# A change to a kernel

A Trainium2 kernel in raw Bass. Each change is traced through the code before it is run; then its result is given, and at the end why.

## The inputs

From the reference program:

~~~python
D_MODEL = 1024
BATCH = 1
SEQ = 512
DEPTH = 1
GRID_W = 64
CTX_LEN = 256
NA_HEADS = 8
NA_HEAD_DIM = 64
NA_WIN_ROWS = 8
NA_WIN_COLS = 16
GLA_HEADS = 4
GLA_DK = 64
GLA_DV = 128
GLA_GATE_RANK = 16
GLA_GATE_TAU = 16.0
GLA_LOG_ALPHA_MIN = -1.0
GLA_CHUNK = 64
ROPE_THETA = 10000.0
D_FF = ((8 * D_MODEL + 3 * 256 - 1) // (3 * 256)) * 256
N_MOD = 6
NORM_EPS = 1e-6
NEG_INF = -1e30
NA_WIDTH = NA_HEADS * NA_HEAD_DIM
GLA_QK_WIDTH = GLA_HEADS * GLA_DK
GLA_V_WIDTH = GLA_HEADS * GLA_DV
IN_SPLITS = (NA_WIDTH, NA_WIDTH, NA_WIDTH, GLA_QK_WIDTH, GLA_QK_WIDTH, GLA_V_WIDTH, GLA_V_WIDTH,
             2 * GLA_GATE_RANK, D_MODEL, D_MODEL)
IN_OFFSETS = tuple(int(o) for o in np.cumsum(IN_SPLITS)[:-1])
D_IN = sum(IN_SPLITS)
DEPTH_2 = 2
MLA_HEADS = 8
MLA_NOPE = 64
MLA_ROPE = 32
MLA_V = 64
MLA_Q_RANK = 256
MLA_KV_RANK = 128
Q_BLOCK = 128
CONV_CH = 512
CONV_WIDTH = 31
RET_HEADS = 4
RET_DK = 128
RET_DV = 256
RET_CHUNK = 128
N_BRANCH = 3
ROPE_BASE = 10000.0
def setup_inputs(seed=0):
    out = dict(first_inputs(seed))
    for name, value in second_inputs(seed + 1).items():
        if name != "x":
            out[name + "_2"] = value
    return out
def setup_inputs(seed=0):
    import zlib
    import numpy as np
    out = dict(_drawn_inputs(seed))
    spreads = {}
    factors = {'na_q_norm_g': 8.0,
     'na_k_norm_g': 8.0,
     'na_rpb': 5.838,
     'gla_norm_g': 4.972,
     'ln_ffn_post_2': 3.261,
     'mla_q_norm_2': 8.0,
     'mla_kv_norm_2': 8.0,
     'conv_ln_g_2': 11.345,
     'conv_ln_b_2': 11.568,
     'ret_gn_g_2': 13.002}
    for name, (base, spread) in spreads.items():
        noise = np.random.default_rng([zlib.crc32(name.encode()), seed]).standard_normal(out[name].shape)
        drawn = base * np.exp(spread * noise) if base else spread * noise
        out[name] = __import__('jax').numpy.asarray(drawn.astype(out[name].dtype))
    for name, factor in factors.items():
        out[name] = (out[name] * factor).astype(out[name].dtype)
    return out
~~~

## The kernel

This version passes the check below. Parts that the changes do not touch are left out, as marked.

~~~python
from contextlib import ExitStack
import numpy as np
import concourse.bass as bass
from concourse import mybir
F32 = mybir.dt.float32
F32R = mybir.dt.float32r
I32 = mybir.dt.int32
ACT = mybir.ActivationFunctionType
ALU = mybir.AluOpType
AX = mybir.AxisListType.X
T = 512
# ... lines 12 to 19 stand in the diff
MSC = float(96 ** -0.5)
RSC = float(128 ** -0.5)
ROUND = 12582912.0
C1 = 6.28125
C2 = float(np.floor((2 * np.pi - C1) * 2.0**20) / 2.0**20)
C3 = float(2 * np.pi - C1 - C2)
PI_IN = 3.1415925
# ... lines 27 to 41 left out
class Signal:
    def __init__(self, sem, at):
        self.sem, self.n, self.at = sem, 0, at
    def up(self, *names):
        self.n += 1
        for name in names:
            self.at[name] = (self.sem, self.n)
        return self.sem, 1
    def last(self):
        return self.sem, self.n
class Hand:
    def __init__(self, e):
        self.e, self.seen = e, {}
    def wait_ge(self, sem, value):
        if sem is not None and self.seen.get(id(sem), 0) < value:
# ... lines 57 to 59 left out
    def then_inc(self, sem, n):
        return self
# ... lines 62 to 67 left out
    def activation(self, *a, **k):
        return self
    def tensor_tensor(self, *a, **k):
        return self
# ... lines 72 to 85 left out
class Homes:
    def __init__(self, n):
        self.free, self.left, self.place, self.over = list(range(n)), {}, {}, {}
    def take(self, name):
        assert name not in self.place, name
        i = self.free.pop(0)
        self.place[name], self.over[name] = i, self.left.get(i, ())
        return name
    def give(self, name, *over):
        self.left[self.place[name]] = over
        self.free.append(self.place[name])
def weave(main, sides, every):
    sides = [s for s in sides]
    n = 0
    for _ in main:
        n += 1
        if n % every == 0:
            sides = [s for s in sides if next(s, "end") != "end"]
    for _ in range(100000):
        sides = [s for s in sides if next(s, "end") != "end"]
        if not sides:
            return
    raise ValueError("a side waits for what is never planned")
class Plan:
    def __init__(self):
        self.steps, self.order = [], []
        self.pages, self.mb, self.sbk = Homes(NPAGE), Homes(4), Homes(4)
        self.loaded = self.split = 0
        self.made = set()
    def step(self, *what):
        self.steps.append(what)
    def w_load(self, b):
        if b < NB and b == self.loaded:
            self.loaded += 1
            self.step("w_load", b)
    def w_split(self, b):
        if b < NB and b == self.split:
            self.split += 1
            self.step("w_split", b)
            self.w_load(b + NR)
    def w_next(self, key):
        s = len(self.order)
        self.order.append(key)
        if s % 8 == 0:
            self.w_split(s // 8 + NH - 1)
        return s
    def linear(self, name, m, kts, groups, every=2):
        for i, k in enumerate(kts):
            s = self.w_next((name, m, k))
            self.step("mm", s, tuple((o, xs[i], None, 0) for o, xs in groups), i == 0, i == len(kts) - 1)
            if i % every == every - 1:
                yield
    def proj(self, name, m, xs, ctx=None, k0=0, bks=None):
        bks = bks or self.mb
        groups = [(bks.take(("o", name, m)), xs)]
        if ctx is not None:
            groups.append((bks.take(("oc", name, m)), ctx))
        yield from self.linear(name, m, range(k0, k0 + len(xs)), groups)
        return groups[0][0]
    def wide(self, items, xs, ctx):
        outs = []
        for name, m in items:
            outs.append([self.mb.take(("o", name, m)), self.mb.take(("oc", name, m))])
        for k in range(8):
            for (name, m), (o, oc) in zip(items, outs):
# ... lines 151 to 180 stand in the diff
        self.step("halves", x, src, made, lane)
        self.pages.give(src, (*x, "hi"), (*x, "lo"))
        return x
    def drop(self, xs, *over):
        for x in xs:
            self.pages.give((*x, "hi"), *over)
            self.pages.give((*x, "lo"), *over)
    def room(self, n):
        for _ in range(1000):
            if len(self.pages.free) >= n:
# ... lines 191 to 199 left out
class Squares:
    def __init__(self, p, tag, width=T, half=None):
        self.p, self.tag, self.w, self.n, self.tail = p, tag, width, 0, None
        self.r, self.c0 = ("r", tag), 0
        if half is not None:
            self.tag, self.w, self.c0 = (tag, half), T // 2, T // 2 * half
    def add(self, src, c0, need, scale=1.0, last=False):
        p, i = self.p, self.n
        p.pages.take(("q", self.tag, i))
        p.step("square", self.tag, i, src, c0, self.w, need, scale)
        if last:
            self.tail = i
            return
        self.n += 1
        if i:
            p.step("square_add", self.tag, i, self.w)
            p.pages.give(("q", self.tag, i), ("qa", self.tag, i))
    def product(self, mat, bks, warm=False):
# ... lines 218 to 223 left out
        if self.tail is not None:
# ... lines 225 to 239 left out
    def rstd(self, n, mat, bks, early=False, warm=False):
        if not early:
            self.product(mat, bks, warm)
        self.rstd_act(n, bks)
        return self.rstd_dve()
    def rstd_steps(self, n, mat, bks):
        self.product(mat, bks)
        self.rstd_act(n, bks)
        yield
        yield
        return self.rstd_dve()
def pause(n):
    for _ in range(n):
        yield
def chain(*gens):
    for g in gens:
        yield from g
def run(gen):
    for _ in gen:
        pass
def yield_from(gen):
    while True:
        try:
            next(gen)
        except StopIteration as end:
            return end.value
def late_feeds(late, norm):
    first = norm(0)
# ... lines 268 to 275 stand in the diff
    proj = p.proj
    step("load_fixed", "prm")
    step("load_fixed", "ccol")
    step("load_fixed", "cst")
    def mod_load(i):
        pages.take(("wmod", i))
        step("load_wmod", i)
    for k in range(8):
        mod_load(k)
    for k in range(8):
        pages.take(("X", k))
# ... lines 287 to 302 left out
    sqx, sqc = Squares(p, "x"), Squares(p, "ctx", TC)
    for k in range(8):
        sqx.add(("X", k), 0, ("X", k))
# ... lines 306 to 315 left out
    def mod_columns(half, part):
        c = 2 * part + half
        mb.take(("modt", c))
        step("mod_columns", c, half, part)
# ... lines 320 to 322 left out
    sqx.product("ones", sbk)
    mod_rows(2)
    mod_columns(0, 0)
    sqc.product("ones", sbk)
    rx = sqx.rstd(1024, "ones", sbk, True)
    mod_rows(1)
    mod_columns(0, 1)
    rc = sqc.rstd(1024, "ones", sbk, True)
    mod_rows(3)
    mod_columns(1, 0)
    for b in range(3):
        p.w_split(b)
# ... lines 335 to 343 left out
    pages.give(rx, ("hs", 7))
# ... lines 345 to 347 left out
    def evict(dst, bank, width=512, bks=mb):
# ... lines 349 to 393 left out
    def side_gla():
        yield from p.ready("z")
        for m in range(2):
# ... lines 397 to 414 left out
            for dr in range(2):
# ... lines 416 to 424 left out
                yield from pause(3)
# ... lines 426 to 429 left out
            for dr in range(2):
                g = (m, dr)
                yield from pause(0 if dr else 3)
# ... lines 433 to 477 left out
        for i in range(6):
            if i < 4:
                sqs[i] = Squares(p, ("og", i))
                sqs[i].add(("og_raw", i), 0, ("og_raw", i))
                yield from pause(2)
            if 1 <= i < 5:
                yield from sqs[i - 1].rstd_steps(128, "ones", sbk)
# ... lines 485 to 494 left out
    def side_na_norm():
        for m in range(4):
            for tag, width in (("kn", 512), ("knc", 256), ("qn", 512)):
                yield from p.ready(("raw", tag, m))
                sq = Squares(p, (tag, m), width)
                sq.add(("raw", tag, m), 0, ("raw", tag, m))
                yield from pause(2)
                r = yield from sq.rstd_steps(64, "bones", sbk)
# ... lines 503 to 536 left out
    def attention(kind, jobs, ready, before, after, middle=lambda job: None):
# ... lines 538 to 563 left out
    def bias_load(h, hf):
        if h < 8 and (h, hf) not in pages_bias:
            pages_bias.add((h, hf))
            pages.take(("bias", h, hf))
            step("load_bias", h, hf)
# ... lines 569 to 638 left out
    weave(chain(main_gla(), main_og(), main_na(), free_context(), main_gates1()),
          [chain(side_gla(), side_na()), side_na_norm(), side_mod()], 1)
    p.drop(H, ("o", "w_mb", 7))
    def branch_one(key, w, gates, M):
        xs = [(key, m) for m in range(4)]
        for m in range(8):
            yield from proj(w, m, xs)
# ... lines 646 to 648 left out
            if M is not None:
                step("gate_add", ("w_mb", m), g)
                pages.give(g, ("ga", g))
                M.append(p.halves(("M", m), ("w_mb", m), ("ga", g)))
        p.drop(xs, ("o", w, 7))
    M = []
    run(p.ready("mod"))
    run(branch_one("o_gla", "w_branch_gla", "w_mb", None))
    run(branch_one("o_na", "w_branch_na", "w_ma", M))
    H2 = [("H2", k) for k in range(8)]
# ... lines 659 to 671 stand in the diff
                if t == 0:
                    pages.take(("H2", k, "hi"))
                    pages.take(("H2", k, "lo"))
                step("h2_hi", k, t)
# ... lines 676 to 682 stand in the diff
    p.drop(M, ("oh", "w_out", 7, 1))
# ... lines 684 to 696 stand in the diff
                    yield from proj("ffn_up" + sfx, j, xs, bks=bks)
                s, og, ou = ("fs", sfx, j), ("o", "ffn_gate" + sfx, j), ("o", "ffn_up" + sfx, j)
                pages.take(s)
                step("ffn_act" if rs is None else "ffn_act_scaled", s, og, ou, rs and rs.r)
                bks.give(og, ("fg", s))
                bks.give(ou, ("fu", s))
                hs.append(p.halves(("fh", sfx, j), s, ("fd", s)))
            if hf == 1:
                p.drop(xs, ("o", "ffn_up" + sfx, FT - 1))
                if rs is not None:
                    pages.give(rs.r, ("fd", ("fs", sfx, FT - 1)))
                return hs
            for m in range(8):
                mb.take(("od", sfx, m))
                yield from p.linear("ffn_down" + sfx, m, range(FH), [(("od", sfx, m), hs)])
# ... lines 712 to 718 stand in the diff
            self.gain, self.ver = gain, ver
            self.xs, self.r = [("in", gain, m) for m in range(8)], ("r", ("in", gain))
        def hi(self, m, t):
            if t == 0:
                pages.take(("in", self.gain, m, "hi"))
                pages.take(("in", self.gain, m, "lo"))
            pages.take(("q", (("in", self.gain), t), m))
            step("in_hi", self.gain, m, t, (*self.ver, m, t))
            if m > 0:
                self.lo(m - 1, t)
            if m == 7:
                self.lo(7, t)
        def lo(self, m, t):
            step("in_lo", self.gain, m, t)
            if m > 0:
# ... lines 734 to 744 stand in the diff
        step("x_add", o, m, 24, old, ("X2a", m), None)
# ... lines 746 to 753 stand in the diff
        step("load_tabA")
        yield from pause(6)
        pages.take(("posf",))
        step("pos_float")
        pages.give(("posi",), ("posf",))
        yield
        for key in ("m", "r"):
# ... lines 761 to 767 left out
    def main_ffn1():
        hs = yield from main_ffn("", H2, out_x, feeds2)
        yield from down_late("", hs, out_x_half)
    weave(main_ffn1(), [side_tables()], 4)
    def layer(l, rs, feeds):
        L = str(l)
        X = rs.xs
        def scaled(dst, bank, bks=mb):
            pages.take(dst)
            step("scaled", dst, bank, rs.r)
            bks.give(bank, dst)
        def tanh_scaled(dst, bank, bks=mb):
            pages.take(dst)
# ... lines 781 to 788 stand in the diff
            scaled(("kpe_raw", l), ("o", "w_kpe" + L, 0))
            pages.take(("kpe", l))
            pages.take(("rq", ("kpe", l)))
            step("rope_kpe", l)
            pages.give(("rq", ("kpe", l)), ("kpe", l))
            pages.give(("kpe_raw", l), ("kpe", l))
            for name in ("cosr", "sinr"):
                pages.take((name, l))
            step("rope_scaled", l, rs.r)
            made.add(("down", l))
        def side_mla():
            yield from p.ready(("down", l))
            s1, s2 = Squares(p, ("kv", l)), Squares(p, ("cq", l))
# ... lines 802 to 805 left out
            r = yield from s1.rstd_steps(128, "ones", sbk)
# ... lines 807 to 810 left out
            r = yield from s2.rstd_steps(256, "ones", sbk)
# ... lines 812 to 817 left out
            yield from pause(3)
# ... lines 819 to 870 left out
            for _ in attention("mla", jobs, lambda job: job[1] // 2 in live, lambda job: None, after):
                next(mk, None)
# ... lines 873 to 875 left out
        def main_conv():
            for m in range(4):
                bks = sbk if m == 0 else mb
                yield from proj("w_cg" + L, m, X, bks=bks)
                tanh_scaled(("ca", l, m), ("o", "w_cg" + L, m), bks)
                yield from proj("w_ca" + L, m, X, bks=bks)
                pages.take(("cap", l, m))
                step("scaled", ("cap", l, m), ("o", "w_ca" + L, m), rs.r)
# ... lines 884 to 887 left out
        def taps(m):
            yield from p.ready(("ca", l, m))
            pages.take(("conv", l, m))
            for n, j in enumerate([15] + [i for i in range(31) if i != 15]):
# ... lines 892 to 903 left out
        def side_conv_norm():
# ... lines 905 to 909 left out
            sq = Squares(p, ("conv", l))
            for m in range(4):
                sq.add(("conv", l, m), 0, ("cc", l, m))
            yield
            yield
            r = yield from sq.rstd_steps(512, "ones", sbk)
# ... lines 916 to 922 left out
        def main_ret(h):
            yield from p.room(17)
            vs = []
            for i in range(2):
                yield from proj("w_rv" + L, 2 * h + i, X)
                scaled(("rvf", l, h, i), ("o", "w_rv" + L, 2 * h + i))
            for i, nm in enumerate(("rk", "rq")):
                yield from proj("w_" + nm + L, h, X)
# ... lines 931 to 939 left out
            for i in range(2):
                yield from proj("w_rg" + L, 2 * h + i, X)
                o = ("o", "w_rg" + L, 2 * h + i)
                pages.take(("rgp", l, h, i))
                step("scaled", ("rgp", l, h, i), o, rs.r)
# ... lines 945 to 949 left out
        def side_ret():
            for h in range(4):
# ... lines 952 to 954 left out
                for j in range(4):
                    sbk.take(("rs", l, h, j))
                    pages.take(("ra", l, h, j))
                    step("ret_scores", l, h, j)
                    sbk.give(("rs", l, h, j), ("ra", l, h, j))
                    if j % 2:
                        yield
                pages.give(("rq", l, h), ("rs", l, h, 3))
                pages.give(("rk", l, h), ("rs", l, h, 3))
# ... lines 964 to 971 left out
                sq = Squares(p, ("ret", l, h))
                for i in range(2):
                    sq.add(("rof", l, h, i), 0, ("rof", l, h, i))
                yield
                yield
                r = yield from sq.rstd_steps(256, "ones", sbk)
# ... lines 978 to 986 left out
        M = []
        def main_branch(i, key, n, w):
            ahead = 0
            gate = lambda m: ("tg", l, 8 * i + m)
            xs = [(key, l, m) for m in range(n)]
            while not all(x in made for x in xs) and ahead < 4 and len(pages.free) >= 8:
                yield from proj("w_gate" + L, 8 * i + ahead, X)
                tanh_scaled(gate(ahead), ("o", "w_gate" + L, 8 * i + ahead))
                ahead += 1
            yield from p.ready(*xs)
            for m in range(8):
                if m >= ahead:
                    yield from p.room(3)
                    yield from proj("w_gate" + L, 8 * i + m, X)
                    tanh_scaled(gate(m), ("o", "w_gate" + L, 8 * i + m))
                yield from proj(w + L, m, xs)
# ... lines 1003 to 1009 left out
            p.drop(xs, ("o", w + L, 7))
        weave(chain(main_mla(), main_conv(), main_ret(0), main_ret(1), main_branch(0, "o_mla", 4, "w_mo"),
                    main_branch(1, "o_conv", 4, "w_pw"), main_ret(2), main_ret(3),
                    main_branch(2, "o_ret", 8, "w_ro")),
              [chain(side_mla(), side_ret()), chain(taps(0), taps(1), taps(2)), taps(3), side_conv_norm()], 1)
        p.drop(X, ("o", "w_gate" + L, 23))
        pages.give(rs.r, ("tgs", ("tg", l, 23)))
        for name in ("cosr", "sinr"):
            pages.give((name, l), ("rq", l, 3))
        sf = [Squares(p, ("mixp", l), half=t) for t in range(2)]
# ... lines 1020 to 1040 stand in the diff
        vf = Input("ffn_pre" + L, ("X3", l))
        feeds = late_feeds(p.late_halves("w_out" + L, range(8), M, out_mix),
                           post_norm(sf, "F", "F", "mix_post" + L, rs.gain, ("X3", l), vf.hi))
        p.drop(M, ("oh", "w_out" + L, 7, 1))
        sf2 = [Squares(p, ("ffnp", l), half=t) for t in range(2)]
        def out_f(m, o):
# ... lines 1047 to 1054 stand in the diff
            return nxt, late_feeds(down_late(L, hs, out_f_half),
                                   post_norm(sf2, "F2", "F2s", "ffn_post" + L, vf.gain, ("X4", 0), nxt.hi))
# ... lines 1057 to 1064 stand in the diff
    with ExitStack() as ctx:
        def sb(name, shape, dt=F32):
            return ctx.enter_context(nc.sbuf_tensor(name, shape, dt))
        def sem(name):
            return ctx.enter_context(nc.semaphore(name))
        pageF, pageR = [], []
        for i in range(NPAGE):
# ... lines 1072 to 1075 left out
        whi = sb("whi", [128, NH, 8, 128], F32R)
        wlo = sb("wlo", [128, NH, 8, 128], F32R)
# ... lines 1078 to 1094 left out
        lin, dot, turn = (Signal(sem(n), at) for n in ("s_linear", "s_dot", "s_turn"))
        whid, acp, fun = (Signal(sem(n), at) for n in ("s_whi", "s_copied", "s_function"))
        vec = Signal(sem("s_vector"), at)
# ... lines 1098 to 1108 left out
        ident, ones, bones = cst[:, 0, :], cst[:, 1, :], cst[:, 2, :]
        mats = {"ones": ones, "bones": bones}
# ... lines 1111 to 1117 left out
        def F(name):
            return pageF[p.pages.place[name]][:, :]
        def R(name):
            return pageR[p.pages.place[name]][:, :]
        def bank(name):
            return banks[p.mb.place[name] if name in p.mb.place else 4 + p.sbk.place[name]][:, :]
# ... lines 1124 to 1129 left out
        def half(x, part):
# ... lines 1131 to 1133 left out
        def cut(ap, t):
            return ap[:, 256 * t:256 * t + 256]
# ... lines 1136 to 1152 left out
        def sync(e):
# ... lines 1154 to 1159 left out
            def load_page(name, src, dst=None):
                for k in over(name):
                    w.wait_ge(*when(*k))
                load(F(name) if dst is None else dst, src, *name)
# ... lines 1164 to 1172 left out
            def load_x(k):
                load_page(("X", k), a["xT"][:, k, :])
            def load_ctx(k):
                load_page(("XC", k), a["cT"][:, k, :])
            def load_bias(h, hf):
                name = ("bias", h, hf)
                load_page(name, a["bias"][2 * h + hf], F(name).rearrange("p (q k) -> p q k", q=2))
# ... lines 1180 to 1186 left out
            def store(m, t):
                w.wait_ge(*when("X4", 1, m, t))
                e.dma_start(out[:, m, 256 * t:256 * t + 256], cut(F(("X", m)), t)).then_inc(
                    *landed(stored, "stored", m, t))
            mine = {f.__name__: f for f in (w_load, load_fixed, load_wmod, load_x, load_ctx, load_bias, load_pos,
                                            load_tabA, store)}
            for kind, *what in p.steps:
                if kind in mine:
                    mine[kind](*what)
            e.wait_ge(*stored.last())
        def tensor(e):
            w = Hand(e)
# ... lines 1199 to 1211 stand in the diff
                    if t is None:
                        w.wait_ge(*when(*x, "hi"))
                        w.wait_ge(*when(*x, "lo"))
                    else:
                        xh, xl, o = xh[:, 256 * t:256 * t + 256], xl[:, 256 * t:256 * t + 256], o[:, c:c + 256]
                        w.wait_ge(*when(*x, "hi", t))
                        w.wait_ge(*when(*x, "lo", t))
                    e.matmul(o, hi, xh, start=first, stop=False)
# ... lines 1220 to 1226 stand in the diff
            def mod_mm(c):
                o = bank(("modb", c))[0:2, :]
                clear(("modb", c))
                w.wait_ge(*when("csil"))
                for k in range(8):
                    w.wait_ge(*when("wmod", 8 * c + k))
                    e.matmul(o, csil[:, k, :], F(("wmod", 8 * c + k)), start=k == 0, stop=k == 7).then_inc(
# ... lines 1234 to 1242 left out
            def square_sum(t, mat, width, n, tail):
# ... lines 1244 to 1247 left out
                i = e.matmul(o, mats[mat], F(("q", t, 0))[:, 0:width], start=True, stop=tail is None)
                if tail is not None:
# ... lines 1250 to 1252 left out
            def to_tokens(dst, src, offs, need):
# ... lines 1254 to 1258 left out
                for j, c in enumerate(offs):
                    t = e.transpose(o[:, 128 * j:128 * j + 128], x[:, c:c + 128], ident)
                t.then_inc(*turn.up(("tb", dst)))
            def mod_sum(c):
# ... lines 1263 to 1265 left out
                for j in range(4):
                    i = e.matmul(o[:, j:j + 1], acc[:, 128 * j:128 * j + 128], ones[:, 0:1], start=True, stop=True)
# ... lines 1268 to 1385 left out
            def conv_mean(l):
                o = bank(("cmean", l))
                clear(("cmean", l))
                for m in range(4):
                    w.wait_ge(*when("conv", l, m))
                    i = e.matmul(o, ones, F(("conv", l, m)), start=m == 0, stop=m == 3)
                i.then_inc(*dot.up(("cmean", l)))
            def ret_scores(l, h, j):
                clear(("rs", l, h, j))
                w.wait_ge(*when("rq", l, h))
                w.wait_ge(*when("rk", l, h))
                e.matmul(bank(("rs", l, h, j)), F(("rk", l, h))[:, 128 * j:128 * j + 128], F(("rq", l, h)),
                         start=True, stop=True).then_inc(*dot.up(("rs", l, h, j)))
# ... lines 1399 to 1406 left out
            mine = {f.__name__: f for f in (
                mm, mod_mm, mod_columns, square_sum, to_tokens, mod_sum, gla_gate, gla_state0, gla_states, gla_scores,
# ... lines 1409 to 1412 left out
        def scalar(e):
# ... lines 1414 to 1421 left out
            def w_split(b):
                w.wait_ge(*when("wraw", b))
                if b >= NH:
                    w.wait_ge(*when("wdone", b - NH))
                e.activation(whi[:, b % NH, :, :], wraw[:, b % NR, :, :], ACT.Copy).then_inc(*whid.up(("whi", b)))
            def square(t, i, src, c0, width, need, scale):
# ... lines 1428 to 1430 left out
                e.activation(F(("q", t, i))[:, 0:width], x, ACT.Square, scale=scale).then_inc(*fun.up(("q", t, i)))
            def warm_ln():
                e.activation(smal[:, 255:256], col("one"), ACT.Ln).then_inc(*fun.up())
            def rstd_act(t, rname, c0, width, scale):
# ... lines 1435 to 1438 left out
                e.activation(r, x, ACT.Ln, scale=scale, bias=col("eps")).then_inc(*fun.up())
                w.wait_ge(*fun.last())
                e.activation(r, r, ACT.Exp, scale=-0.5).then_inc(*fun.up(("re", t)))
                clear(("v", t))
                e.activation(v, x, ACT.Identity, scale=scale, bias=col("eps")).then_inc(*fun.up(("v", t)))
            def mod_row(c):
                clear(("modrow", c))
                w.wait_ge(*when("modb", c))
                e.activation(F(("modrow", c))[0:2, :], bank(("modb", c))[0:2, :], ACT.Copy).then_inc(
                    *acp.up(("modrow", c)))
            def h_in(k):
                clear(("H", k, "hi"))
                w.wait_ge(*when("ht", k))
                e.activation(R(("H", k, "hi")), F(("ht", k)), ACT.Copy).then_inc(*acp.up(("H", k, "hi")))
                clear(("HC", k))
                w.wait_ge(*when("hct", k))
                e.activation(R(("HC", k))[:, 0:256], F(("hct", k))[:, 0:256], ACT.Copy).then_inc(
                    *acp.up(("HC", k, "hi")))
            def halves(x, src, made, lane):
                clear((*x, "hi"))
                w.wait_ge(*when(*made))
                e.activation(R((*x, "hi")), F(src), ACT.Copy).then_inc(*acp.up(*all_of((*x, "hi"))))
            def evict(dst, o, width):
                clear(dst)
                w.wait_ge(*when(*o))
                e.activation(F(dst)[:, 0:width], bank(o)[:, 0:width], ACT.Copy).then_inc(*acp.up(dst))
            def evict_half(dst, o, t):
# ... lines 1466 to 1472 stand in the diff
                e.activation(by8(F(dst)), by64(bank(o)), ACT.Copy).then_inc(*acp.up(dst))
            def evict_z():
                clear(("z",))
                clear(("zc",))
                w.wait_ge(*when("o", "w_lr", 0))
                e.activation(F(("z",))[0:32, :], bank(("o", "w_lr", 0))[0:32, :], ACT.Copy).then_inc(*acp.up(("z",)))
                w.wait_ge(*when("oc", "w_lr", 0))
                e.activation(F(("zc",))[0:32, 0:256], bank(("oc", "w_lr", 0))[0:32, 0:256], ACT.Copy).then_inc(
                    *acp.up(("zc",)))
            def to_tokens(dst, src, offs, need):
# ... lines 1483 to 1485 left out
                e.activation(F(dst)[:, 0:n], bank(("tb", dst))[:, 0:n], ACT.Copy).then_inc(*acp.up(dst))
            def gla_gate(m, dr):
                g = (m, dr)
                w.wait_ge(*when("lad", g))
                e.activation(F(("la", g)), F(("la", g)), ACT.Exp, scale=-1.0).then_inc(*fun.up(("lae", g)))
                w.wait_ge(*when("lacd", g))
                x = F(("lac", g))[:, 0:256]
                e.activation(x, x, ACT.Exp, scale=-1.0).then_inc(*fun.up(("lace", g)))
# ... lines 1494 to 1500 left out
            def gla_decays(m, dr):
# ... lines 1502 to 1506 left out
                if dr == 0:
                    w.wait_ge(*when("PC", g))
                    e.activation(x, PC, ACT.Exp, scale=-1.0, bias=F(("PC", g))[:, 255:256]).then_inc(
# ... lines 1510 to 1518 left out
                w.wait_ge(*fun.last())
                e.activation(B, B, ACT.Exp, scale=-1.0).then_inc(*fun.up(("a2", g)))
            def gla_out(m, hp):
# ... lines 1522 to 1524 left out
                e.activation(F(("og_raw", h)), bank(("ob", h)), ACT.Copy).then_inc(*acp.up(("og_raw", h)))
# ... lines 1526 to 1531 left out
            def na_out(m):
                clear(("o_na_f", m))
                w.wait_ge(*when("nab", m))
                e.activation(by64(F(("o_na_f", m))), by8(bank(("nab", m))), ACT.Copy).then_inc(
                    *acp.up(("o_na_f", m)))
            def silu_gate(h):
                clear(("og", h))
                w.wait_ge(*when("o", "w_og", h))
                e.activation(F(("og", h)), bank(("o", "w_og", h)), ACT.Tanh, scale=0.5).then_inc(*fun.up(("ogt", h)))
            def tanh_gate(dst, o):
                clear(dst)
                w.wait_ge(*when(*o))
                e.activation(F(dst), bank(o), ACT.Tanh, scale=0.5).then_inc(*fun.up(dst))
            def h2_hi(k, t):
# ... lines 1546 to 1548 left out
                e.activation(cut(R(("H2", k, "hi")), t), F(("h2t", k, t))[:, 0:256], ACT.Copy).then_inc(
                    *acp.up(*both(("H2", k, "hi"), t)))
# ... lines 1551 to 1557 left out
            def in_hi(gain, m, t, ver):
                x = ("in", gain, m, "hi")
# ... lines 1560 to 1562 left out
                e.activation(cut(R(x), t), cut(F(("X", m)), t), ACT.Copy, scale=col(gain, m)).then_inc(
                    *acp.up(*both(x, t)))
                q = ("q", (("in", gain), t), m)
                clear(q)
                e.activation(F(q)[:, 0:256], cut(F(("X", m)), t), ACT.Square).then_inc(*fun.up(q))
            def trig(key):
# ... lines 1569 to 1571 left out
                w.wait_ge(*fun.last())
                e.activation(an, an, ACT.Abs).then_inc(*fun.up())
                w.wait_ge(*fun.last())
                e.activation(an, an, ACT.Sin, scale=-1.0, bias=col("halfpi")).then_inc(*fun.up(("cos", key)))
            def decay_logs():
                s = smal[:, 144:160]
                e.activation(s, col("decay", 0, 16), ACT.Abs).then_inc(*fun.up())
                w.wait_ge(*fun.last())
                e.activation(s, s, ACT.Exp, scale=-1.0).then_inc(*fun.up())
                w.wait_ge(*fun.last())
                e.activation(s, s, ACT.Ln, bias=col("one")).then_inc(*fun.up(("dlog",)))
            def tanh_scaled(dst, o, r):
                w.wait_ge(*when("tgs", dst))
                e.activation(F(dst), F(dst), ACT.Tanh, scale=0.5).then_inc(*fun.up(dst))
            def mla_k(l, j, hp):
# ... lines 1587 to 1589 left out
                e.activation(F(("ks", l, h))[0:64, :], bank(("o", f"w_kn{l}", j))[64 * hp:64 * hp + 64, :],
                             ACT.Copy).then_inc(*acp.up(("ks", l, h)))
            def mla_q(l, h):
# ... lines 1593 to 1595 left out
                e.activation(F(("qs", l, h))[0:64, :], bank(("o", f"w_uq{l}", h))[0:64, :], ACT.Copy).then_inc(
                    *acp.up(("qs", l, h)))
            def tap(l, m, n, j):
# ... lines 1599 to 1604 left out
                e.activation(F(("tap", l, n))[:, 0:hi - lo], F(("ca", l, m))[:, lo + s:hi + s], ACT.Copy,
                             scale=col(f"w_dw{l}", 31 * m + j)).then_inc(*fun.up(("tap", l, n)))
# ... lines 1607 to 1610 left out
            def ret_gate(l, h, i):
                clear(("rg", l, h, i))
                w.wait_ge(*when("rgp", l, h, i))
                e.activation(F(("rg", l, h, i)), F(("rgp", l, h, i)), ACT.Tanh, scale=0.5).then_inc(
# ... lines 1615 to 1618 left out
            mine = {f.__name__: f for f in (
                silu_c, w_split, square, warm_ln, rstd_act, mod_row, h_in, halves, evict, evict_half, evict_turned, evict_z,
# ... lines 1621 to 1626 left out
        def vector(e):
# ... lines 1628 to 1631 left out
            def after():
                w.wait_ge(*vec.last())
# ... lines 1634 to 1667 left out
            def h_in(k):
# ... lines 1669 to 1672 left out
                e.scalar_tensor_tensor(t, F(("X", k)), A1[:, k, 0:1], F(("r", "x")), ALU.mult, ALU.mult).then_inc(
                    *vec.up(("hs", k)))
# ... lines 1675 to 1845 left out
            def gated(g, o):
                w.wait_ge(*when(*g))
                w.wait_ge(*when(*o))
                e.scalar_tensor_tensor(F(g), F(g), 1.0, bank(o), ALU.add, ALU.mult).then_inc(*vec.up(("gd", g)))
            def gate_add(acc, g):
                after()
                e.tensor_tensor(F(acc), F(acc), F(g), ALU.add).then_inc(*vec.up(("ga", g)))
# ... lines 1853 to 1859 stand in the diff
                    w.wait_ge(*when(*k))
                e.scalar_tensor_tensor(x, y, modr[:, c + m:c + m + 1], x, ALU.mult, ALU.add).then_inc(
                    *vec.up(*([new] if t is None else both(new, t))))
            def h2_hi(k, t):
                h = F(("h2t", k, t))[:, 0:256]
                clear(("h2t", k, t))
                w.wait_ge(*when("rr", ("x1", t)))
                e.scalar_tensor_tensor(h, cut(F(("X", k)), t), A2[:, k:k + 1], cut(F(("r", "x1")), t), ALU.mult,
# ... lines 1868 to 1870 left out
            def h2_lo(k, t):
# ... lines 1872 to 1875 left out
                e.tensor_tensor(cut(R(lo), t), F(("h2t", k, t))[:, 0:256], cut(bc(R(hi)), t), ALU.subtract).then_inc(
# ... lines 1877 to 1891 left out
            def in_lo(gain, m, t):
                lo, hi = ("in", gain, m, "lo"), ("in", gain, m, "hi")
# ... lines 1894 to 1896 left out
                e.scalar_tensor_tensor(cut(R(lo), t), cut(F(("X", m)), t), col(gain, m), cut(bc(R(hi)), t), ALU.mult,
                                       ALU.subtract).then_inc(*vec.up(*both(lo, t)))
            def in_sum(gain, m, t):
                if m not in (2, 5, 7):
                    return
                tag = (("in", gain), t)
# ... lines 1903 to 2050 left out
            def ret_scores(l, h, j):
                o0 = 384 - 128 * j
                clear(("ra", l, h, j))
                w.wait_ge(*when("rs", l, h, j))
                w.wait_ge(*when("tD", l, h))
                e.scalar_tensor_tensor(F(("ra", l, h, j)), bank(("rs", l, h, j)), RSC, tabD[:, o0:o0 + 512], ALU.mult,
# ... lines 2057 to 2066 left out
            def post_norm(f, made, gain, prev, r, m, ver, t):
                x, y = cut(F(("X", m)), t), cut(F(f), t)
                w.wait_ge(*when(*made))
                w.wait_ge(*when("rr", (r[1], t)))
                e.scalar_tensor_tensor(y, y, col(gain, m), cut(F(r), t), ALU.mult, ALU.mult).then_inc(*vec.up())
                after()
                for k in (("in", prev, m, "hi", t), ("in", prev, m, "lo", t), ("q", (("in", prev), t), m)):
                    w.wait_ge(*when(*k))
                e.tensor_tensor(x, x, y, ALU.add).then_inc(*vec.up(*both(ver, t)))
            def ffn_sum(l, m, o, t):
# ... lines 2077 to 2083 stand in the diff
                mod_sum, mod_last, gated, gate_add, x_add, h2_hi, h2_lo, ffn_act, ffn_act_scaled, in_lo, in_sum,
                pos_float, trig, decay_logs, scaled, tanh_scaled, rope_kpe, mla_q, mla_k, rope_scaled, rope_ret,
                kv_normed, cq_normed, glu, tap, conv_bias, conv_mean, conv_silu, ret_centre, ret_gate, ret_decay,
                ret_scores, ret_normed, post_norm, ffn_sum)}
            for kind, *what in p.steps:
                if kind in mine:
                    mine[kind](*what)
        def gpsimd(e):
# ... lines 2092 to 2095 left out
            def w_split(b):
                if b >= NH:
                    w.wait_ge(*when("wdone", b - NH))
                w.wait_ge(*when("wraw", b))
                w.wait_ge(*when("whi", b))
                e.tensor_tensor(wlo[:, b % NH, :, :], wraw[:, b % NR, :, :], bc(whi[:, b % NH, :, :]),
                                ALU.subtract).then_inc(*wlod.up(("wlo", b)))
# ... lines 2103 to 2119 left out
            def in_sum(gain, m, t):
                if m in (2, 5, 7):
                    return
                tag = (("in", gain), t)
# ... lines 2124 to 2137 left out
            mine = {f.__name__: f for f in (w_split, h_in, halves, in_sum, tap)}
# ... lines 2139 to 2141 left out
        for engine in (sync, tensor, scalar, vector, gpsimd):
            engine(Dry())
        for s in (lin, dot, turn, whid, acp, fun, vec, wlod, low, stored, *raw, *land):
# ... lines 2145 to 2191 left out
def weights(inp):
# ... lines 2193 to 2198 left out
    m = {
# ... lines 2200 to 2203 left out
        "ffn_gate": inp["w_ffn_gate"][0], "ffn_up": inp["w_ffn_up"][0], "ffn_down": inp["w_ffn_down"][0],
# ... lines 2205 to 2207 left out
    for l in range(2):
        L = str(l)
# ... lines 2210 to 2216 left out
        m.update({
            "w_cq" + L: w[:, o[0]:o[1]], "w_kv" + L: w[:, o[1]:o[2]], "w_kpe" + L: kpe,
# ... lines 2219 to 2224 left out
            "ffn_up" + L: inp["ffn_w_up_2"][l], "ffn_down" + L: inp["ffn_w_down_2"][l],
        })
    return m
def stream(mats, order):
    out = np.zeros((NB, 128, 8, 128), np.float32)
    for s, key in enumerate(order):
        if key is not None:
# ... lines 2232 to 2234 left out
def params(inp):
# ... lines 2236 to 2258 left out
    for l in range(2):
        L = str(l)
# ... lines 2261 to 2267 left out
SHAPES = {
    "wst": ((NB, 128, 8, 128), F32), "prm": ((128, NPC), F32), "ccol": ((128, 8, 2), F32),
# ... lines 2270 to 2273 left out
def arrays(inp, order):
# ... lines 2275 to 2281 left out
    got = {
        "wst": stream(weights(inp), order), "prm": params(inp),
# ... lines 2284 to 2289 left out
    return {k: np.ascontiguousarray(v) for k, v in got.items()}
def kernel(**inputs):
    import concourse.bacc as _bacc
    from concourse.bass_utils import run_bass_kernel_spmd as _run
    inp = {k: np.asarray(v) for k, v in inputs.items()}
    nc = _bacc.Bacc("TRN2", target_bir_lowering=False, num_devices=1)
    aps = {k: nc.dram_tensor(f"in_{k}", s, dt, kind="ExternalInput").ap() for k, (s, dt) in SHAPES.items()}
# ... lines 2297 to 2299 left out
    got = arrays(inp, p.order)
    r = _run(nc, [{f"in_{k}": v for k, v in got.items()}], core_ids=[0])
    y = r.results[0]["out_x"]
    return np.ascontiguousarray(y.transpose(1, 0, 2).reshape(1024, 512).T)[None]
~~~

## The check

Each version is built for the chip and then run in the instruction-level simulator with its race detector on. The run must end, and the outputs must be finite and agree with the reference within bounds. A version can fail by a data race, a semaphore race, a deadlock, NaN or inf, wrong values, a read of memory that it has not written, or a refusal by the build. The simulator fills memory that was never written with NaN and refuses most reads of bytes that still belong to an earlier tile.

## Change 1, to the kernel above

~~~diff
--- before.py
+++ after.py
@@ -12,8 +12,8 @@
 TC = 256
 EPS = 1e-6
 FT = 22
-FH = 11
-NB = 506
+FH = 14
+NB = 429
 NR, NH = 3, 4
 NPAGE = 70
 NLAND = 100
@@ -151,30 +151,47 @@
                 s = self.w_next((name, m, k))
                 self.step("mm", s, ((o, xs[k], None, 0), (oc, ctx[k], None, 0)), k == 0, k == 7)
                 yield
+    def held(self, keys):
+        s = len(self.order)
+        assert s % 8 == 0 and len(keys) == 8 * NH
+        self.w_split(s // 8 + NH - 1)
+        self.order += keys
+        return s
+    def again(self, s, i):
+        if i and i % 8 == 0:
+            self.w_split((s + i) // 8 + NH - 1)
     def wide_halves(self, items, xs, feeds):
         outs = [self.mb.take(("o", name, m)) for name, m in items]
+        s = self.held([(name, m, k) for k in range(8) for name, m in items])
         for t in range(2):
             feed = iter(feeds[t])
-            for k in range(8):
-                for (name, m), o in zip(items, outs):
-                    s = self.w_next((name, m, k))
-                    self.step("mm", s, ((o, xs[k], t, 256 * t),), k == 0, k == 7)
-                    next(feed, None)
-                    yield
+            for i in range(32):
+                if t:
+                    self.again(s, i)
+                next(feed, None)
+                self.step("mm", s + i, ((outs[i % 4], xs[i // 4], t, 256 * t),), i < 4, i >= 28, t == 1)
+                yield
             run(feed)
     def late_halves(self, name, kts, xs, on_out):
+        for m in range(4):
+            o = self.mb.take(("oh", name, m))
+            for i, k in enumerate(kts):
+                s = self.w_next((name, m, k))
+                self.step("mm", s, ((o, xs[i], None, 0),), i == 0, i == 7)
+                yield 0
+            self.mb.give(o, *[on_out(m, t, o) for t in range(2)])
+        s = self.held([(name, m, k) for m in range(4, 8) for k in kts])
         for t in range(2):
-            for g in range(2):
-                ms = range(4 * g, 4 * g + 4)
-                outs = [self.mb.take(("oh", name, m, t)) for m in ms]
-                for i, k in enumerate(kts):
-                    for m, o in zip(ms, outs):
-                        s = self.w_next((name, m, k))
-                        self.step("mm", s, ((o, xs[i], t, 0),), i == 0, i == len(kts) - 1)
-                        yield t
-                for m, o in zip(ms, outs):
-                    on_out(m, t, o)
-                    yield t
+            for i in range(32):
+                m, k = 4 + i // 8, i % 8
+                if k == 0:
+                    o = self.mb.take(("oh", name, m, t))
+                if t:
+                    self.again(s, i)
+                self.step("mm", s + i, ((o, xs[k], t, 256 * t),), k == 0, k == 7, t == 1)
+                yield t
+                if k == 7:
+                    self.mb.give(o, on_out(m, t, o))
     def halves(self, x, src, made, lane="vector"):
         self.pages.take((*x, "hi"))
         self.pages.take((*x, "lo"))
@@ -268,8 +285,7 @@
     for t in late:
         if t:
             next(first, None)
-    run(first)
-    return norm(1), ()
+    return chain(first, norm(1))
 def planned():
     p = Plan()
     pages, mb, sbk, step, made = p.pages, p.mb, p.sbk, p.step, p.made
@@ -659,13 +675,14 @@
     sq = [Squares(p, "x1", half=t) for t in range(2)]
     def out_x1(m, t, o):
         step("x_add", o, m, 0, (("hs", m), ("q", "x", m)), ("X1", m), t)
-        mb.give(o, ("X1", m, t))
         sq[t].add(("X", m), 256 * t, ("X1", m, t), last=m == 7)
+        return ("X1", m, t)
     def norm_x2(t):
-        yield from pause(4)
+        yield from pause(5)
         sq[t].product("ones", sbk, True)
-        yield
+        yield from pause(3)
         r = sq[t].rstd(1024, "ones", sbk, True)
+        yield from pause(5)
         for k in range(9):
             if k < 8:
                 pages.take(("h2t", k, t))
@@ -676,7 +693,7 @@
             if k > 0:
                 step("h2_lo", k - 1, t)
                 pages.give(("h2t", k - 1, t), ("H2", k - 1, "lo", t))
-            yield
+            yield from pause(2)
         if t:
             pages.give(r, ("h2s", 7, 1))
     feeds2 = late_feeds(p.late_halves("w_out", range(8), M, out_x1), norm_x2)
@@ -684,13 +701,13 @@
     def main_ffn(sfx, xs, on_out, feeds, rs=None):
         for hf in range(2):
             hs = []
-            for j in range(FH * hf, FH * hf + FH):
+            for j in range(FH) if hf == 0 else range(FH, FT):
                 bks = mb
                 if j == 0:
                     yield from p.wide_halves([(n + sfx, i) for i in range(2) for n in ("ffn_gate", "ffn_up")], xs,
-                                             feeds)
+                                             (feeds, () if rs is None else rs.rms(0)))
                     if rs is not None:
-                        rs.rms()
+                        run(rs.rms(1))
                 if j >= 2:
                     bks = sbk if rs is not None and j == 2 else mb
                     yield from proj("ffn_gate" + sfx, j, xs, bks=bks)
@@ -712,7 +729,7 @@
                 on_out(m, ("od", sfx, m))
             p.drop(hs, ("od", sfx, 7))
     def down_late(sfx, hs, on_half):
-        yield from p.late_halves("ffn_down" + sfx, range(FH, 2 * FH), hs, on_half)
+        yield from p.late_halves("ffn_down" + sfx, range(FH, FT), hs, on_half)
         p.drop(hs, ("oh", "ffn_down" + sfx, 7, 1))
     class Input:
         def __init__(self, gain, ver):
@@ -734,11 +751,11 @@
                 step("in_sum", self.gain, m, t)
                 tag = (("in", self.gain), t)
                 pages.give(("q", tag, m), ("qa", tag, m))
-        def rms(self):
-            for t in range(2):
-                sq = Squares(p, ("in", self.gain), half=t)
-                sq.n = 8
-                sq.rstd(1024, "ones", sbk)
+        def rms(self, t):
+            sq = Squares(p, ("in", self.gain), half=t)
+            sq.n = 8
+            yield from pause(0 if t else 4)
+            yield from sq.rstd_steps(1024, "ones", sbk)
     v0 = Input("mix_pre0", ("X2",))
     def out_x(m, o):
         old = (("h2s", m, 1), ("q", ("x1", 0), m), ("q", ("x1", 1), m))
@@ -746,8 +763,8 @@
         mb.give(o, ("X2a", m))
     def out_x_half(m, t, o):
         step("x_add", o, m, 24, (("X2a", m),), ("X2", m), t)
-        mb.give(o, ("X2", m, t))
         v0.hi(m, t)
+        return ("X2", m, t)
     def side_tables():
         pages.take(("posi",))
         step("load_pos")
@@ -781,8 +798,9 @@
             step("tanh_scaled", dst, bank, rs.r)
             bks.give(bank, ("tgs", dst))
         def main_mla():
-            yield from p.wide_halves([("w_kv" + L, 0), ("w_cq" + L, 0), ("w_cq" + L, 1), ("w_kpe" + L, 0)], X, feeds)
-            rs.rms()
+            yield from p.wide_halves([("w_kv" + L, 0), ("w_cq" + L, 0), ("w_cq" + L, 1), ("w_kpe" + L, 0)], X,
+                                     (feeds, rs.rms(0)))
+            run(rs.rms(1))
             scaled(("kv", l), ("o", "w_kv" + L, 0))
             for m in range(2):
                 scaled(("cq", l, m), ("o", "w_cq" + L, m))
@@ -1020,21 +1038,22 @@
         def out_mix(m, t, o):
             if t == 0:
                 pages.take(("F", l, m))
-            sf[t].add(o, 0, o, 0.5, m == 7)
+            sf[t].add(o, 256 * t, o, 0.5, m == 7)
             step("evict_half", ("F", l, m), o, t)
-            mb.give(o, ("F", l, m, t))
+            return ("F", l, m, t)
         def post_norm(sf, f, done, gain, prev, ver, each):
             def half(t):
-                yield from pause(4)
+                yield from pause(5)
                 sf[t].product("ones", sbk, True)
-                yield
+                yield from pause(3)
                 r = sf[t].rstd(1024, "ones", sbk, True)
+                yield from pause(5)
                 for m in range(8):
                     step("post_norm", (f, l, m), (done, l, m, t), gain, prev, r, m, (*ver, m), t)
                     if t:
                         pages.give((f, l, m), (*ver, m, t))
                     each(m, t)
-                    yield
+                    yield from pause(2)
                 if t:
                     pages.give(r, (*ver, 7, 1))
             return half
@@ -1047,8 +1066,8 @@
             evict(("F2", l, m), o)
         def out_f_half(m, t, o):
             step("ffn_sum", l, m, o, t)
-            mb.give(o, ("F2s", l, m, t))
             sf2[t].add(("F2", l, m), 256 * t, ("F2s", l, m, t), last=m == 7)
+            return ("F2s", l, m, t)
         hs = yield_from(main_ffn(L, vf.xs, out_f, feeds, vf))
         nxt = Input("mix_pre1", ("X4", 0))
         if l == 0:
@@ -1057,8 +1076,8 @@
         last = late_feeds(down_late(L, hs, out_f_half),
                           post_norm(sf2, "F2", "F2s", "ffn_post" + L, vf.gain, ("X4", 1),
                                     lambda m, t: step("store", m, t)))
-        run(last[0])
-    layer(1, *layer(0, v0, ((), ())))
+        run(last)
+    layer(1, *layer(0, v0, ()))
     assert len(p.order) == 8 * NB, len(p.order) / 8
     return p
 def program(nc, a, out, p):
@@ -1199,13 +1218,13 @@
             def clear(name):
                 for k in over(name):
                     w.wait_ge(*when(*k))
-            def mm(s, groups, first, last):
+            def mm(s, groups, first, last, free=True):
                 b, j = divmod(s, 8)
                 hi, lo = whi[:, b % NH, j, :], wlo[:, b % NH, j, :]
                 w.wait_ge(*when("whi", b))
                 w.wait_ge(*when("wlo", b))
                 for n, (name, x, t, c) in enumerate(groups):
-                    if first and not (t and c):
+                    if first:
                         clear(name)
                     xh, xl = half(x, "hi"), half(x, "lo")
                     o = bank(name)[:, 0:256] if x[0] == "HC" else bank(name)
@@ -1220,7 +1239,7 @@
                     e.matmul(o, hi, xl, start=False, stop=False)
                     i = e.matmul(o, lo, xh, start=False, stop=last)
                     names = [name] if last else []
-                    if j == 7 and n == len(groups) - 1:
+                    if free and j == 7 and n == len(groups) - 1:
                         names.append(("wdone", b))
                     if names:
                         i.then_inc(*lin.up(*names))
@@ -1466,7 +1485,7 @@
                 if t == 0:
                     clear(dst)
                 w.wait_ge(*when(*o))
-                e.activation(cut(F(dst), t), bank(o)[:, 0:256], ACT.Copy, scale=0.5).then_inc(*acp.up((*dst, t)))
+                e.activation(cut(F(dst), t), cut(bank(o), t), ACT.Copy, scale=0.5).then_inc(*acp.up((*dst, t)))
             def evict_turned(dst, o):
                 clear(dst)
                 w.wait_ge(*when(*o))
@@ -1853,7 +1872,7 @@
             def x_add(o, m, c, old, new, t):
                 x, y = F(("X", m)), bank(o)
                 if t is not None:
-                    x, y = cut(x, t), y[:, 0:256]
+                    x, y = cut(x, t), cut(y, t)
                 w.wait_ge(*when("mod"))
                 w.wait_ge(*when(*o))
                 for k in old:
@@ -2077,7 +2096,7 @@
                 x = cut(F(("F2", l, m)), t)
                 w.wait_ge(*when(*o))
                 w.wait_ge(*when("F2", l, m))
-                e.tensor_tensor(x, x, bank(o)[:, 0:256], ALU.add).then_inc(*vec.up(("F2s", l, m, t)))
+                e.tensor_tensor(x, x, cut(bank(o), t), ALU.add).then_inc(*vec.up(("F2s", l, m, t)))
             mine = {f.__name__: f for f in (
                 silu_c, square_add, rstd_dve, mod_columns, h_in, halves, rope_gla, gla_gate, gla_scan, gla_decays, gla_state0,
                 gla_states, gla_scores, gla_normed, na_normed, na_bias, soft_exp, soft_norm, silu_gate, mod_acc,
~~~

### Trace

1. Hunks in order.
- `FH` 11 to 14, `NB` 506 to 429.
- New `held`/`again`: four weight blocks (32 tiles) stay in `whi`/`wlo` for two passes. `wide_halves` reads each tile twice. `late_halves` does m 0..3 at full width, and m 4..7 in two column halves from held weights.
- `late_feeds` returns `chain(first, norm(1))` and no longer runs `first` out.
- `out_x1`, `out_x_half`, `out_mix`, `out_f_half` return the releasing name instead of giving the bank. Pauses in `norm_x2`/`post_norm` grow.
- `main_ffn` splits 14/8 and feeds `rs.rms(0)` in pass 1. `rms` becomes a generator.
- `mm` gains `free`, and clears at every `first`. `evict_half`, `x_add`, `ffn_sum` and the square in `out_mix` read columns `256*t`.

2. Does `assert len(p.order) == 8 * NB` hold? Five `wide_halves` calls (two `main_mla`, three ffn) drop from 64 to 32 tiles: 160. Three w_out calls drop from 128 to 64: 192. Three ffn downs go from 88+176=264 to 112+64=176: 264. The sum is 616 = 77 blocks, and 506-77=429. The count agrees.

3. Does `assert s % 8 == 0 and len(keys) == 8 * NH` hold? Keys are 8*4=32 in both users, with `range(FH, FT)` = 14..21 giving eight. Inside `late_halves` 32 tiles come first. FFN projections add multiples of 8 and the first down adds 112. Branch projections come as 8 outputs of 4 or 8 tiles. The MLA side projections are partly left out; nothing printed breaks alignment.

4. Weight ring. Let s=8q. Earlier `w_next` calls split up to q+2, and `held` splits q+3, which waits for `wdone` q-1. Pass 0 uses q..q+3 with `free` = False. In pass 1, `again` at i=8 emits the split of q+4 into slot q%4, waiting `wdone` q. That is raised by tile i=7 of pass 1 through `if free and j == 7`, emitted just before. i=16 and 24 give q+5, q+6. The next block start, q+4, asks for q+7, so `b == self.split` keeps matching, also when a held run directly follows another. No slot is overwritten between passes, because the only `wdone` is the pass-1 one.

5. Tile-to-operand mapping. Wide: key order is k outer, item inner; the step uses `outs[i % 4]`, `xs[i // 4]`. Tile 0 is k 0 item 0, tile 17 is k 4 item 1, tile 31 is k 7 item 3. Late: m outer, `kts` inner; `m, k = 4 + i // 8, i % 8` and `xs[k]`; tile 0 is m 4, tile 31 is m 7. These match.

6. PSUM groups. Wide pass 1 starts in columns 256..511 of banks whose columns 0..255 are finished. The Trainium skill's PSUM page says the starting matmul clears bits, not data, over the bank; pass 0 groups ended at i>=28 and nothing adds to them again, so the data stays. Late tiles use a bank per (m,t), one group open at a time. Full-width m<4 uses one group of 512 fp32 columns, exactly a bank.

7. Bank release. For m<4, `self.mb.give(o, *[on_out(m, t, o) for t in range(2)])` runs both outs first and then names both halves. For m>=4 the single name is passed. `clear(name)` in `mm` waits for them. In `out_mix` the ACT square is issued before `evict_half`, whose name releases the bank. The skill's PSUM page gives ACT strict FIFO; the retained F name comes from the later ACT read. Vector reads of the same bank do not occur there, so no two engines read it.

8. Columns. A late tile with t writes `o[:, c:c + 256]`, c=256*t. Readers use `cut(bank(o), t)`, i.e. 0..255 or 256..511; the same cut is right for m<4 full banks. `sf[t].add(o, 256 * t, ...)` passes c0 to `square`; its operand line is left out, though c0 and width are its parameters and 256*t is already used for X and F2.

9. Could `late_feeds` leave norm(0) unfinished, so that wide pass 0 waits on something emitted later? Late yields 1 exactly 32 times, after out(7,0) has been emitted. norm(0): five pauses, product on the 6th next, rstd on the 9th, m=0 on the 14th, m=7 on the 28th, end on the 30th. `norm_x2` has k=8 on the 30th and ends on the 32nd. All half-0 operands precede wide pass 0.

10. norm(1) rides pass 0. out(7,1) is emitted when late resumes after its last yield. The product is on the 6th next, before tile i=5; the ninth gives rstd; m=7 comes at the 28th, and `run(feed)` finishes. Pass 1 waits `hi`/`lo` with t=1, all emitted. The product's squares depend only on late tiles and work emitted before wide pass 0, so tensor never waits on its own later instructions.

11. `rms(0)` runs during pass 1, after half-0 sums are emitted; `run(rs.rms(1))` follows before `scaled` uses `rs.r`. `layer(0, v0, ())` gives an empty first feed, with v0's `hi` calls made in `out_x_half`. There t=0 and t=1 alternate for m 0..3; pages are taken at t=0 first, and tags carry t, so sums remain per half.

12. Pages. hs grows from 22 to 28. At a layer's first down: X 8, inputs 16, hs 28, F2 8, r 1, position tables about 4: 65 of 70. The tables' exact total cannot be formed from printed lines. During late ffn hs is 16, less than before.

13. Names. `("oh", ..., 7, 1)` used by drops is still raised by m=7, t=1. Full-width `mm` waits `(*x, "hi")`, published by `halves` through `all_of`. `("F", l, m, t)`, `("F2s", l, m, t)`, `("X1", m, t)` are published before their waits are needed. post_norm in half 0 and evict into half 1 of F touch different columns.

14. Weighing: no certain fault appears. The riskiest new access is the second read of held weights in `whi`, closed by `if free and j == 7 and n == len(groups) - 1`. Residual doubt lies in the unseen square operand line, page total and alignment. The forecast is that the version passes.

Verdict before the run: it passes the check (chance of passing: 82 in 100).

### Result

The version passed the check.

## Why change 1 passed

A near version failed with a data race:

~~~text
PsumBankConflict: PSUM bank conflict (core 0): PE WRITE(bank0) and the earlier DVE READ(bank0) both use PSUM bank 0, partitions 0-31, and nothing orders them: the earlier instruction is DVE instruction #492 and engine PE is only synchronized with DVE instructions through #490.
[cut]
~~~

From that version to this one:

~~~diff
--- before.py
+++ after.py
@@ -1225,5 +1225,5 @@
                 w.wait_ge(*when("wlo", b))
                 for n, (name, x, t, c) in enumerate(groups):
-                    if first and not (t and c):
+                    if first:
                         clear(name)
                     xh, xl = half(x, "hi"), half(x, "lo")
@@ -1486,5 +1486,5 @@
                     clear(dst)
                 w.wait_ge(*when(*o))
-                e.activation(cut(F(dst), t), bank(o)[:, 0:256], ACT.Copy, scale=0.5).then_inc(*acp.up((*dst, t)))
+                e.activation(cut(F(dst), t), cut(bank(o), t), ACT.Copy, scale=0.5).then_inc(*acp.up((*dst, t)))
             def evict_turned(dst, o):
                 clear(dst)
@@ -1873,5 +1873,5 @@
                 x, y = F(("X", m)), bank(o)
                 if t is not None:
-                    x, y = cut(x, t), y[:, 0:256]
+                    x, y = cut(x, t), cut(y, t)
                 w.wait_ge(*when("mod"))
                 w.wait_ge(*when(*o))
@@ -2097,5 +2097,5 @@
                 w.wait_ge(*when(*o))
                 w.wait_ge(*when("F2", l, m))
-                e.tensor_tensor(x, x, bank(o)[:, 0:256], ALU.add).then_inc(*vec.up(("F2s", l, m, t)))
+                e.tensor_tensor(x, x, cut(bank(o), t), ALU.add).then_inc(*vec.up(("F2s", l, m, t)))
             mine = {f.__name__: f for f in (
                 silu_c, square_add, rstd_dve, mod_columns, h_in, halves, rope_gla, gla_gate, gla_scan, gla_decays, gla_state0,
~~~

The riskiest point is PSUM bank reuse in the second column pass of `late_halves`. For m 4..7 each (m, t) takes its own bank by `o = self.mb.take(("oh", name, m, t))`, and the t=1 tiles now pass `256 * t`, so c is 256. A bank taken there may still be read by its previous user. The wait for that reader is `clear(name)` in `mm`, now under `if first:`.

The near version kept `if first and not (t and c):`. Its late t=1 tiles have t=1 and c=256, so their clear was skipped. The message fits: a PE write to bank 0 was ordered only through DVE #490, while DVE #492 still read that bank. Likely the reader is the `x_add` of a late output and the writer a t=1 late tile; the message names neither.

The old guard was safe in the earlier kernel because late tiles passed c as 0. Only pass 1 of `wide_halves` met t and c both nonzero, and it wrote the same bank names that pass 0 had cleared.

The rule, from the message and the Trainium skill's PSUM page: accesses by two engines to one bank and quadrant must be ordered. The near version on a chip is not run.

The trace in hindsight. Step 7 decided it: "`clear(name)` in `mm` waits for them", and `if first:` makes that true for the t=1 late tiles. The trace noted the removed guard in step 1 but did not ask what it had skipped, and step 14 placed the main risk in `whi` instead.

The recount agrees: 160+192+264=616 tiles, 77 blocks, 506-77=429; `norm_x2` ends on the 32nd next.

Steps 3, 8 and 12 rested partly on left-out lines, and step 12 guessed about 4 table pages. The pass settles the alignment assertion, the square operand and the page count for this build and simulation.

To carry over. When a change moves a PSUM write to a nonzero column offset, check each condition that tests that offset to decide whether the bank's release wait is made, especially where the tile takes a newly allocated bank.
